# A change to a kernel

A Trainium2 kernel in raw Bass. Each change is traced through the code before it is run; then its result is given, and at the end why.

## The inputs

From the reference program:

~~~python
D_MODEL = 1024
BATCH = 1
SEQ = 512
DEPTH = 1
RET_HEADS = 4
RET_DK = 64
RET_DV = 128
RET_CHUNK = 128
DSA_HEADS = 8
DSA_KV_HEADS = 2
DSA_HD = 64
IDX_HEADS = 8
IDX_HD = 64
TOPK_MAX = 256
Q_BLOCK = 128
N_EXPERTS = 32
TOP_K = 4
D_EXPERT = D_MODEL
SWIGLU_LIMIT = 7.0
SWIGLU_ALPHA = 1.702
MOE_BLOCK = 128
EPS = 1e-6
RET_W = RET_HEADS * RET_DV
DSA_W = DSA_HEADS * DSA_HD
MIX_W = RET_W + DSA_W
IN_SPLITS = (RET_HEADS * RET_DK,
             RET_HEADS * RET_DK,
             RET_W,
             RET_W,
             DSA_HEADS * DSA_HD,
             DSA_KV_HEADS * DSA_HD,
             DSA_KV_HEADS * DSA_HD,
             IDX_HEADS * IDX_HD,
             IDX_HD,
             IDX_HEADS)
IN_COLS = sum(IN_SPLITS)
kernel_name = 'hybrid_retention_dsa_moe_layer'
_drawn_inputs = setup_inputs
def setup_inputs(seed: int = 0) -> dict:
    key = jax.random.key(seed)
    ks = jax.random.split(key, 16)
    f32 = jnp.float32
    def nrm(k, shape, scale):
        return jax.random.normal(k, shape, f32) * scale
    return {
        'x': nrm(ks[0], (BATCH, SEQ, D_MODEL), 1.0),
        'c': nrm(ks[1], (BATCH, D_MODEL), 1.0),
        'ada_w': nrm(ks[2], (DEPTH, D_MODEL, 6 * D_MODEL), 0.5 * D_MODEL ** -0.5),
        'ada_b': nrm(ks[3], (DEPTH, 6 * D_MODEL), 0.02),
        'norm1_g': 1.0 + nrm(ks[4], (DEPTH, D_MODEL), 0.02),
        'w_in': nrm(ks[5], (DEPTH, D_MODEL, IN_COLS), D_MODEL ** -0.5),
        'mix_scale': 1.0 + nrm(ks[6], (DEPTH, MIX_W), 0.02),
        'w_o': nrm(ks[7], (DEPTH, MIX_W, D_MODEL), MIX_W ** -0.5),
        'norm2_g': 1.0 + nrm(ks[8], (DEPTH, D_MODEL), 0.02),
        'router_w': nrm(ks[9], (DEPTH, D_MODEL, N_EXPERTS), D_MODEL ** -0.5),
        'router_b': nrm(ks[10], (DEPTH, N_EXPERTS), 0.01),
        'w_gu': nrm(ks[11], (DEPTH, N_EXPERTS, D_MODEL, 2 * D_EXPERT), D_MODEL ** -0.5),
        'b_gu': nrm(ks[12], (DEPTH, N_EXPERTS, 2 * D_EXPERT), 0.01),
        'w_down': nrm(ks[13], (DEPTH, N_EXPERTS, D_EXPERT, D_MODEL), D_EXPERT ** -0.5),
        'b_down': nrm(ks[14], (DEPTH, N_EXPERTS, D_MODEL), 0.01),
        'final_g': 1.0 + nrm(ks[15], (D_MODEL,), 0.02),
    }
def setup_inputs(seed=0):
    import zlib
    import numpy as np
    out = dict(_drawn_inputs(seed))
    spreads = {}
    factors = {'norm1_g': 3.105,
     'mix_scale': 6.937,
     'norm2_g': 11.527,
     'router_b': 21.462,
     'b_gu': 43.538,
     'b_down': 180.167,
     'final_g': 22.802}
    for name, (base, spread) in spreads.items():
        noise = np.random.default_rng([zlib.crc32(name.encode()), seed]).standard_normal(out[name].shape)
        drawn = base * np.exp(spread * noise) if base else spread * noise
        out[name] = __import__('jax').numpy.asarray(drawn.astype(out[name].dtype))
    for name, factor in factors.items():
        out[name] = (out[name] * factor).astype(out[name].dtype)
    return out
~~~

## The kernel

This version passes the check below. Parts that the changes do not touch are left out, as marked.

~~~python
import math
from contextlib import ExitStack
import numpy as np
import concourse.bass as bass
from concourse import mybir
ALU = mybir.AluOpType
ACT = mybir.ActivationFunctionType
AX = mybir.AxisListType
F32 = mybir.dt.float32
F32R = mybir.dt.float32r
BF16 = mybir.dt.bfloat16
I32 = mybir.dt.int32
U32 = mybir.dt.uint32
P = 128
D = 1024
S = 512
T = S // P
KD = D // P
EPS = 1e-6
RH, RDV = 4, 128
# ... lines 21 to 23 left out
E = 32
K = 4
# ... lines 26 to 37 left out
SLOT = 2048
SLOTS = 6
SEQUENCE = "A" * 8 + "WWWBBBWBWBBW" + "BWBBW" * 2 + "BBWBWB" + "OOOO"
LOAD_A, LOAD_W, LOAD_B, LOAD_O = [[n for n, m in enumerate(SEQUENCE) if m == which] for which in "AWBO"]
# ... lines 42 to 46 left out
AHEAD = 4
# ... lines 48 to 59 left out
A_M0 = A_RK + 2
A_RV = A_M0 + 1
# ... lines 62 to 78 stand in the diff
          w_gu, b_gu, w_down, b_down, final_g, out):
    x = x.rearrange("b s d -> (b s) d")
# ... lines 81 to 88 left out
    with ctx:
        def sb(name, shape, dt=F32):
            return ctx.enter_context(nc.sbuf_tensor(name, shape, dt))
        def sem(name):
            return ctx.enter_context(nc.semaphore(name))
# ... lines 94 to 99 stand in the diff
        area_at = nc.sbuf_base - 4 * AREA
        def view(at, *dims):
            n = int(np.prod(dims))
            assert at + n <= AREA, (at, dims)
            v = area[:, at:at + n]
            if len(dims) == 2:
                v = v.rearrange("p (a b) -> p a b", a=dims[0])
            if len(dims) == 3:
                v = v.rearrange("p (a b c) -> p a b c", a=dims[0], b=dims[1])
            return v
# ... lines 110 to 131 left out
        SC_AT = [None, 0, 256, 640]
        work = view(17824, 512)
        decay = view(15136, RH, S)
# ... lines 135 to 142 stand in the diff
        isl = view(5632, 2 * K, P)
        xg = view(16384, D)
        xgT = view(4608, KD, P)
        uc = view(11264, D)
        ys = view(12288, D)
        sg = view(13312, D)
        act = view(17408, D)
        g2_row = view(9216, D)
        fg_row = view(10240, D)
        b_raw = view(11264, 3 * D)
        b_part = view(14336, 3 * D // 2).bitcast(BF16)[0:96, :]
        ident = sb("ident", [P, P])
# ... lines 155 to 158 left out
        after = dist[:, P:2 * P]
# ... lines 160 to 165 left out
        vecT = sb("vecT", [P, 72])
# ... lines 167 to 170 left out
        modB = sb("modB", [P, 16])
        a1 = sb("a1", [P, KD])
        a2 = sb("a2", [P, KD])
        ss = sb("ss", [P, 16])
        rt = sb("rt", [P, 16])
        ri = sb("ri", [P, 16])
# ... lines 177 to 181 left out
        rb = sb("rb", [P, E])
# ... lines 183 to 197 left out
        with ExitStack() as projecting:
# ... lines 199 to 213 stand in the diff
        x_hi = sb("x_hi", [P, KD, P], F32R)
# ... lines 215 to 229 left out
        landed = [sem(f"landed{i}") for i in range(SLOTS)]
        raw_in = [sem(f"raw_in{i}") for i in range(SLOTS)]
        hi_ready, lo_ready, chunk_used = sem("hi_ready"), sem("lo_ready"), sem("chunk_used")
        xhi_ready, xlo_ready = sem("xhi_ready"), sem("xlo_ready")
        ada_used = sem("ada_used")
# ... lines 235 to 241 stand in the diff
        csig_ready = sem("csig_ready")
# ... lines 243 to 246 left out
        affine_ready = sem("affine_ready")
# ... lines 248 to 255 left out
        scales_ready = sem("scales_ready")
# ... lines 257 to 263 stand in the diff
        places_ready, places_used = sem("places_ready"), sem("places_used")
# ... lines 265 to 267 left out
        tables_ready, bias_in, bias_ready = sem("tables_ready"), sem("bias_in"), sem("bias_ready")
# ... lines 269 to 281 left out
        def slot(n):
            s = n % SLOTS
            return ring[:, s * SLOT:(s + 1) * SLOT]
# ... lines 285 to 298 left out
        def half_done(h):
# ... lines 300 to 303 left out
            if h < 20:
                return dve_full, D_RG + T
            return act_full, A_RV + T * ((h - 20) // 2 + 1)
        def abank(j):
            return bank[j % 3]
        def hbank(k):
            return bank[1 + k % 7]
        def dbank(j):
            return bank[3] if j == D_RG + T - 1 else bank[4 + j % 3]
        class Opening:
            def __init__(self, i):
                self.i, self.n0 = i, CHUNKS * i
# ... lines 316 to 319 left out
            def landed(self, c):
                s = self.raw_slot(c)
                return raw_in[s], 16 * ((self.n0 + c + 4) // SLOTS + (1 if s >= 4 else 0))
        class Later:
# ... lines 324 to 327 left out
            def raw_slot(self, c):
                return c % SLOTS
# ... lines 330 to 335 stand in the diff
        def half_cols(n):
            return slice((n % 2) * 512, (n % 2) * 512 + 512)
        block = ctx.enter_context(nc.Block())
        @block.sync
        def _(sp):
            sp.dma_start(cs[:], c.rearrange("o (p k) -> p (o k)", p=P)).then_inc(small_in, 16)
            sp.dma_start(vec_in[0:48, :], ada_b.rearrange("o (j p) -> (o j) p", p=P)).then_inc(small_in, 16)
            sp.dma_start(vec_in[48:56, :], norm1_g.rearrange("o (j p) -> (o j) p", p=P)).then_inc(small_in, 16)
            sp.dma_start(vec_in[56:64, :], norm2_g.rearrange("o (j p) -> (o j) p", p=P)).then_inc(small_in, 16)
            sp.dma_start(vec_in[64:72, :], mix_scale.rearrange("o (j p) -> (o j) p", p=P)).then_inc(small_in, 16)
            for t in range(T):
                sp.dma_start(xs[:, t, :], x[t * P:(t + 1) * P, :]).then_inc(x_in[t], 16)
            def load(n, dst, src):
                sp.dma_start(dst, src).then_inc(landed[n % SLOTS], 16)
# ... lines 350 to 353 left out
            def slot_free(n):
                which = SEQUENCE[n]
                if which == "A":
                    sp.wait_ge(ada_used, LOAD_A.index(n) + 1)
                elif which == "B":
                    sp.wait_ge(rest_used, LOAD_B.index(n) + 1)
                elif which == "W":
                    sp.wait_ge(w_lo_ready, 2 * LOAD_W.index(n) + 2)
            def w_in_load(i, n):
                if i == 0:
                    d = wcols(n, 136)
                    sp.dma_start(d[:, :, 0:64], win[:, :, 2816:2880]).then_inc(key_in, 16)
                    sp.dma_start(d[:, :, 64:128], win[:, :, 2816:2880]).then_inc(key_in, 16)
                    load(n, d[:, :, 128:136], win[:, :, 2880:2888])
                elif i in (4, 5):
                    d = wcols(n)
                    for a in range(2):
                        for b in range(2):
# ... lines 372 to 374 left out
                            if (a, b) == (1, 1):
                                q.then_inc(landed[n % SLOTS], 16)
# ... lines 377 to 395 left out
            def gu_chunk(period, c, e):
                s = period.raw_slot(c)
                sp.dma_start(raw(s), w_gu[e, c * P:(c + 1) * P, :]).then_inc(raw_in[s], 16)
            def down_chunk(period, c, q, e):
                s = period.raw_slot(c)
                src = w_down[e, 2 * q * P:(2 * q + 2) * P, :].rearrange("(p k) n -> p k n", k=2)
                sp.dma_start(raw(s).rearrange("p (k n) -> p k n", k=2), src).then_inc(raw_in[s], 16)
            def raw_free(period, c):
                sp.wait_ge(lo_ready, period.at(c) - (SLOTS - 1))
            def opening(i, e):
                period = Opening(i)
# ... lines 407 to 416 stand in the diff
            def steady(i, e, e_before):
# ... lines 418 to 433 left out
            sp.wait_ge(tables_ready, 1)
# ... lines 435 to 444 left out
            sp.wait_ge(all_scattered, 1)
            for t in range(T):
                sp.dma_start(xs[:, t, :], sum_dram[t * P:(t + 1) * P, :]).then_inc(y_in[t], 16)
            for n in range(2 * T):
                t, cols = n // 2, half_cols(n)
# ... lines 450 to 453 left out
        def _(pool):
            steps = [0]
            def done(ins):
                steps[0] += 1
                ins.then_inc(pool_step, 1)
                pool.wait_ge(pool_step, steps[0])
# ... lines 460 to 490 left out
            pool.wait_ge(dve_taken, D_RG + T)
# ... lines 492 to 506 left out
                               g_vals[32 * g:32 * g + 1, :]).then_inc(g_stored, 16)
# ... lines 508 to 521 stand in the diff
                pool.wait_ge(xn2_ready, t + 1)
                pool.dma_start(xn2_dram[t * P:(t + 1) * P, :], xn2[:, t, :]).then_inc(xn2_stored, 16)
# ... lines 524 to 529 stand in the diff
            last_sum = pool.to_reg(S + P - 1)
            def gather():
                pool.indirect_dma_start(out=xg, out_offset=None, in_=xn2_dram,
                                        in_offset=bass.IndirectOffsetOnAxis(ap=gidx[:, 0:1], axis=0),
                                        bounds_check=last_token, oob_is_err=False).then_inc(gathered, 16)
            def choose_bias(sel, at, ready):
                pool.tensor_copy(sel[:], hot96[:, at].broadcast_to((96, P))).then_inc(ready, 1)
# ... lines 537 to 604 left out
        def _(a):
            steps = [0]
            def done(ins):
                steps[0] += 1
                ins.then_inc(act_step, 1)
                a.wait_ge(act_step, steps[0])
            def copy(dst, src, scale=1.0):
                return nc.scalar.activation(dst, src, ACT.Copy, scale=scale)
            def affine(dst, src, scale, bias):
                return nc.scalar.activation(dst, src, ACT.Identity, scale=scale, bias=bias)
# ... lines 615 to 685 left out
            def rows_out_of_bank(half):
                a.wait_ge(rest_used, KD * (half + 1))
                copy(mrow[:, half, :], bank[7][:]).then_inc(mrow_ready, 1)
            def turned_rows(half):
                j = (A_M0, A_M1)[half]
                src = abank(j).rearrange("p (j g r) -> p g j r", j=4, r=32)[:, 2 - 2 * half:4 - 2 * half, :, 0]
# ... lines 692 to 699 left out
            def sigmoid_rg(t):
                a.wait_ge(dve_full, D_RG + t + 1)
                nc.scalar.activation(rsig[:, t, :], dbank(D_RG + t)[:], ACT.Sigmoid).then_inc(rgsig_ready, 1)
# ... lines 703 to 708 left out
            for c in range(2):
# ... lines 710 to 716 stand in the diff
                    done(nc.scalar.activation(sq[:, 0:P], b[:, n * P:(n + 1) * P], ACT.Square,
                                              accum_out=ss[:, n * RH + h:n * RH + h + 1]))
                copy(ro[:, :, h, :], b[:].rearrange("p (t e) -> p t e", t=T)).then_inc(ro_taken, 1)
# ... lines 720 to 728 left out
            def turned(i):
                q, t = divmod(i, T)
                a.wait_ge(turned_full, 2 * i + 1)
                if q >= 2:
                    a.wait_ge(values_full, q - 1)
# ... lines 734 to 736 left out
                copy(prT[:, 2 * (q % 2) + 1, 0:t + 1, t * P:(t + 1) * P],
                     bank[5][:, 0:(t + 1) * P].rearrange("p (m n) -> p m n", n=P)).then_inc(turned_odd, 1)
            def values_out(half):
# ... lines 740 to 752 stand in the diff
                    for k in range(RH):
                        retention_out(k)
                if TURN_LAG <= i < STEPS + TURN_LAG:
                    turned(i - TURN_LAG)
# ... lines 757 to 790 stand in the diff
                    a.wait_ge(xt_full, i * 2 + (half + 1))
                    for q in range(4):
                        k = 4 * half + q
                        last = affine(xgT[:, k, :], bank[6 + half][:, q * P:(q + 1) * P], a2[:, k:k + 1],
                                      modB[:, k:k + 1])
                    last.then_inc(xt_taken, 1)
                    a.wait_ge(xt_taken, i * 2 + (half + 1))
                    copy(x_hi[:, 4 * half:4 * half + 4, :], xgT[:, 4 * half:4 * half + 4, :]).then_inc(xhi_ready, 1)
# ... lines 799 to 806 left out
            first = 0
# ... lines 808 to 837 left out
            first = None
# ... lines 839 to 853 left out
        def _(pe):
            def free(j):
                if j >= 3:
                    pe.wait_ge(act_taken, j - 2)
            def dfree(j):
                if j >= 3 and j != D_RG + T - 1:
                    pe.wait_ge(dve_taken, j - 2)
            def have(n):
                pe.wait_ge(landed[n % SLOTS], 16 * (n // SLOTS + 1))
# ... lines 863 to 878 left out
            def rest_turned(half):
                j = (A_M0, A_M1)[half]
                pe.wait_ge(mrow_ready, 2 + half)
                free(j)
                for q in range(4):
                    mm = pe.transpose(abank(j)[:, q * P:(q + 1) * P], mrow[:, half, q * P:(q + 1) * P], ident[:])
                mm.then_inc(act_full, 1)
# ... lines 886 to 902 left out
            def exact(o, left_hi, left_lo, right_hi, right_lo, first, last):
                pe.matmul(o, left_hi, right_hi, start=first, stop=False)
                pe.matmul(o, left_hi, right_lo, start=False, stop=False)
                return pe.matmul(o, left_lo, right_hi, start=False, stop=last)
# ... lines 907 to 952 left out
            def by_token(o, h, t):
                pair, rows = slice(h % AHEAD, h % AHEAD + 2), slice(t * P, (t + 1) * P)
# ... lines 955 to 960 left out
            for c in range(2):
                rest_rows(LOAD_W[7 + c], LOAD_W[8 + c])
                pe.wait_ge(w_lo_ready, 16 + 2 * c + 2)
                for t in range(T):
                    mm = by_token(dbank(D_RG + t)[:, 256 * c:256 * c + 256], 16 + 2 * c, t)
                    if c == 1:
                        mm.then_inc(dve_full, 1)
                if c == 0:
                    mm.then_inc(rg_half, 1)
            for c in range(2):
                rest_rows(LOAD_W[9 + c], LOAD_W[10 + c])
                pe.wait_ge(w_lo_ready, 20 + 2 * c + 2)
                for t in range(T):
                    j = A_RV + c * T + t
                    free(j)
                    by_token(abank(j)[:, 0:256], 20 + 2 * c, t).then_inc(act_full, 1)
            rest_rows(LOAD_W[-1], len(SEQUENCE))
            pe.wait_ge(act_taken, A_RV + 2 * T)
            def ret_scores(h):
                lo = HD * (h % 2)
                for m in range(T):
                    j = D_RS + h * T + m
                    dfree(j)
                    pe.matmul(dbank(j)[:, 0:RS_W[m]], rkT[lo:lo + HD, h // 2, m * P:(m + 1) * P],
                              rqT[lo:lo + HD, h // 2, m * P:S], start=True, stop=True).then_inc(dve_full, 1)
            def ret_rows(h):
                b = bank[3 + 4 * (h % 2)]
                if h >= 2:
                    pe.wait_ge(ro_taken, h - 1)
                elif h == 1:
                    rest_turned(1)
                pe.wait_ge(dve_taken, D_RS + h * T + T)
                for n in range(T):
                    for m in range(n + 1):
                        at = RS_AT[m] + (n - m) * P
                        mm = pe.matmul(b[:, n * P:(n + 1) * P], rs[:, h % 2, at:at + P],
                                       rv[:, m, h * P:(h + 1) * P], start=(m == 0), stop=(m == n))
                mm.then_inc(ro_full, 1)
            ret_scores(0)
            ret_scores(1)
            ret_rows(0)
            ret_scores(2)
            ret_rows(1)
            ret_scores(3)
            ret_rows(2)
# ... lines 1006 to 1015 left out
            def turn_probs(i):
                t = i % T
                for b, taken in enumerate((turned_even, turned_odd)):
# ... lines 1019 to 1021 left out
                    for m in range(t + 1):
                        mm = pe.transpose(bank[4 + b][:, m * P:(m + 1) * P], pr[:, i % 4, b, m * P:(m + 1) * P],
                                          ident[:])
                    mm.then_inc(turned_full, 1)
            def values(q):
# ... lines 1027 to 1033 stand in the diff
                        mm = pe.matmul(bank[6 + b][at:at + HD, m * P:S], av[:, m, b * HD:(b + 1) * HD],
                                       prT[:, 2 * (q % 2) + b, m, m * P:S], start=(m == 0), stop=(m == T - 1))
# ... lines 1036 to 1042 stand in the diff
            pe.wait_ge(act_taken, A_RV + 2 * T)
            pe.wait_ge(ro_taken, RH)
            pe.wait_ge(dve_taken, D_RS + T * RH)
            for i in range(STEPS + VALUE_LAG):
                if i < STEPS:
                    logits(i)
                if i == STEPS:
                    pe.wait_ge(logits_taken, 2 * STEPS)
                    pe.wait_ge(ret_ready, T * RH)
                    for k in range(RH):
                        turn_retention(k)
                if TURN_LAG <= i < STEPS + TURN_LAG:
# ... lines 1055 to 1092 stand in the diff
                pe.wait_ge(hot_ready, t + 1)
                j = D_[f"c{t}"]
                dfree(j)
# ... lines 1096 to 1098 left out
                mm.then_inc(dve_full, 1)
            def places(t):
                pe.wait_ge(places_ready, t + 1)
                for k in range(K):
                    n = (t % 2) * K + k
                    mm = pe.matmul(bank[7][:, 0:P], isl[:, n, :], isq[:, n, :], start=(t == 0 and k == 0),
# ... lines 1105 to 1110 stand in the diff
            turn_rows(0)
            mixed(2, 0)
# ... lines 1113 to 1131 left out
            pe.transpose(bank[1][:, 0:P], tabT, ident[:]).then_inc(table_full, 1)
# ... lines 1133 to 1151 left out
            def gate_up(period):
# ... lines 1153 to 1161 left out
                for c in range(GU):
                    pe.wait_ge(lo_ready, period.at(c) + 1)
                    for b in range(4):
                        cols = slice(b * 512, b * 512 + 512)
# ... lines 1166 to 1170 left out
            def down(period, c0):
# ... lines 1172 to 1179 left out
                for n in range(DN):
                    c = c0 + n
                    pe.wait_ge(lo_ready, period.at(c) + 1)
                    for k in range(2):
                        kk = 2 * n + k
                        for q in range(2):
                            cols = slice(k * D + q * 512, k * D + q * 512 + 512)
# ... lines 1187 to 1233 left out
        def _(v):
            steps = [0]
            def done(ins):
                steps[0] += 1
                ins.then_inc(dve_step, 1)
                v.wait_ge(dve_step, steps[0])
            tt, ts, stt = nc.vector.tensor_tensor, nc.vector.tensor_scalar, nc.vector.scalar_tensor_tensor
# ... lines 1241 to 1289 left out
            def act_rest(i):
                for half in range(2):
                    v.wait_ge(ahi_ready, i * 2 + (half - 1))
                    at = slice(4 * half, 4 * half + 4)
                    tt(act_lo[:, at, :], bank[6 + half].rearrange("p (k n) -> p k n", k=4),
                       act_hi[:, at, :].bitcast(F32), ALU.subtract).then_inc(alo_ready, 1)
# ... lines 1296 to 1313 left out
            for t in range(T):
                v.wait_ge(rgsig_ready, t + 1)
                tt(rgs[:, t, :], dbank(D_RG + t)[:], rsig[:, t, :], ALU.mult).then_inc(dve_taken, 1)
            def gate_rows():
                v.wait_ge(g_bias_in, 64)
                v.wait_ge(mrow_ready, 3)
# ... lines 1320 to 1327 stand in the diff
                    v.wait_ge(ro_full, h - 1)
                for m in range(T):
                    j = D_RS + h * T + m
                    v.wait_ge(dve_full, j + 1)
                    tt(rs[:, h % 2, RS_AT[m]:RS_AT[m] + RS_W[m]], dbank(j)[:, 0:RS_W[m]],
                       decay[:, h, 0:RS_W[m]], ALU.mult).then_inc(dve_taken, 1)
# ... lines 1334 to 1345 left out
            def normalised(i):
# ... lines 1347 to 1350 left out
                for b in range(2):
                    p = pr[:, i % 4, b, 0:w]
                    ts(p, p, pinv[:, i % 4, b:b + 1], None, ALU.mult).then_inc(norm_ready, 1)
            v.wait_ge(act_taken, A_M1 + 1)
            done(tt(modB[:], modB[:], vecT[:, 24:40], ALU.add))
# ... lines 1356 to 1361 stand in the diff
                    biased(i)
                if i == RET_FROM:
                    v.wait_ge(ro_summed, 1)
                    done(nc.vector.reciprocal(ri[:], rt[:]))
                for r in range(2 * (i - RET_FROM), 2 * (i - RET_FROM) + 2):
                    if 0 <= r < T * RH:
                        o = rgs[:, r // RH, (r % RH) * P:(r % RH + 1) * P]
                        stt(out=o, in0=ro[:, r // RH, r % RH, :], scalar=ri[:, r:r + 1], in1=o,
# ... lines 1370 to 1375 stand in the diff
                o = xs[:, t, q * 512:(q + 1) * 512]
                v.wait_ge(dve_full, j + 1)
                tt(tmp, dbank(j)[:], g_row[:, q * 512:(q + 1) * 512], ALU.mult).then_inc(dve_taken, 1)
                v.wait_ge(dve_taken, j + 1)
                tt(o, o, tmp, ALU.add).then_inc(x2_ready, 1)
                v.wait_ge(x2_ready, 2 * t + q + 1)
            def inverse(t):
                v.wait_ge(rms_root, 2 + t)
                nc.vector.reciprocal(ri[:, t:t + 1], rt[:, t:t + 1]).then_inc(rms_inv, 1)
# ... lines 1385 to 1391 stand in the diff
                done(nc.vector.tensor_copy(idxf[:, t * K:(t + 1) * K], idx8[:, t, 0:K]))
                o = hot[:, t * K:(t + 1) * K, :]
                done(tt(o, iota_p[:, 0:E].unsqueeze(1).broadcast_to((P, K, E)),
                        idxf[:, t * K:(t + 1) * K].unsqueeze(2).broadcast_to((P, K, E)), ALU.is_equal))
                nc.vector.tensor_reduce(hot32[:, t, :], o.rearrange("p k e -> p e k"), AX.X,
                                        ALU.add).then_inc(hot_ready, 1)
            def place(t):
                c4 = slice(t * K, (t + 1) * K)
                j = D_[f"c{t}"]
                v.wait_ge(dve_full, j + 1)
                tt(hotC, hot[:, c4, :], dbank(j)[:, 0:E].unsqueeze(1).broadcast_to((P, K, E)),
                   ALU.mult).then_inc(dve_taken, 1)
                v.wait_ge(dve_taken, j + 1)
# ... lines 1405 to 1415 left out
                at = (t % 2) * K
                tt(isq[:, at:at + K, :], iota_p.unsqueeze(1).broadcast_to((P, K, P)),
                   blk[:, c4].unsqueeze(2).broadcast_to((P, K, P)), ALU.is_equal)
                for k in range(K):
# ... lines 1420 to 1443 stand in the diff
            residual(3, 0)
# ... lines 1445 to 1474 left out
            ts(sel16[:], iota_p[:, 0:16], pos[:, 0:1], flag[:, 0:1], ALU.is_equal, ALU.mult).then_inc(table_in, 1)
            tt(dgate[:], top8[:, :, 0:K], top8[:, :, 0:1].broadcast_to((P, T, K)), ALU.subtract).then_inc(gate_diff, 1)
            lo(Opening(0), 1)
            v.wait_ge(table_full, 3)
            done(nc.vector.tensor_copy(dstf[:, E:48], bank[4][:, 0:16]))
# ... lines 1480 to 1486 stand in the diff
            v.wait_ge(gate_exp, 1)
            done(nc.vector.tensor_reduce(ss[:, 0:T], gates[:], AX.X, ALU.add))
            done(nc.vector.reciprocal(ri[:, 0:T], ss[:, 0:T]))
            tt(gates[:], gates[:], ri[:, 0:T].unsqueeze(2).broadcast_to((P, T, K)), ALU.mult).then_inc(gates_ready, 1)
            v.wait_ge(last_rows_in, 32)
            def clip(i, full):
                v.wait_ge(chunk_used, full)
                ts(uc, banks[:, 1024:2048], LIMIT + 1.0, 1.0 - LIMIT, ALU.min, ALU.max).then_inc(up_ready, 1)
            def swiglu(i):
                v.wait_ge(up_ready, i + 1)
                v.wait_ge(glu_ready, i + 1)
                stt(out=act, in0=sg, scalar=GLU_TOP, in1=uc, op0=ALU.min, op1=ALU.mult).then_inc(act_ready, 1)
            def rows_out(i, full):
# ... lines 1500 to 1503 left out
                stt(out=ys, in0=banks[:, 2048:3072], scalar=gate, in1=g2_row, op0=ALU.mult,
                    op1=ALU.mult).then_inc(y_ready, 1)
# ... lines 1506 to 1571 left out
~~~

## The check

Each version is built for the chip and then run in the instruction-level simulator with its race detector on. The run must end, and the outputs must be finite and agree with the reference within bounds. A version can fail by a data race, a semaphore race, a deadlock, NaN or inf, wrong values, a read of memory that it has not written, or a refusal by the build. The simulator fills memory that was never written with NaN and refuses most reads of bytes that still belong to an earlier tile.

## Change 1, to the kernel above

~~~diff
--- before.py
+++ after.py
@@ -62,17 +62,20 @@
 A_M1 = A_RV + 2 * T
 A_MIX = A_M1 + 1
 A_H2 = A_MIX + RH
+NOT_TAKEN = RH
 D_RG = 0
 D_RS = D_RG + T
 D_WO = D_RS + T * RH
-AFTER_MIX = [f"o{t}{q}" for t in range(T - 1) for q in range(2)] + ["l0", "o30", "c0", "l1", "o31"]
+AFTER_MIX = ["o00", "rb"] + [f"o{t}{q}" for t in range(T - 1) for q in range(2)][1:] + ["l0", "o30", "c0", "l1", "o31"]
 AFTER_MIX += ["c1", "l2", "l3", "c2", "c3"]
+MIX_ORDER = [0, 1, 2, 3, 4, 6, 5, 7]
 D_ = {name: D_WO + n for n, name in enumerate(AFTER_MIX)}
 W_HALVES = 24
 PAIRS = [(q, 4 + (q ^ 1)) for q in range(4)]
 STEPS = 4 * T
 TURN_LAG, VALUE_LAG = 3, 5
 RET_FROM = 5
+WO_AT = [5, 9]
 SPLIT_EVERY = 3
 H_DVE = 5
 def build(nc, x, c, ada_w, ada_b, norm1_g, w_in, mix_scale, w_o, norm2_g, router_w, router_b,
@@ -94,6 +97,7 @@
         banks = ctx.enter_context(nc.psum_tensor("bank", [P, 4096], F32))
         bank = [banks[:, 512 * i:512 * i + 512] for i in range(8)]
         ring = sb("ring", [P, SLOTS * SLOT])
+        ring_r = nc.alloc_sbuf_tensor_at("ring_r", [P, SLOTS * SLOT], F32R, offset=nc.sbuf_base - 4 * SLOTS * SLOT)
         xs = sb("xs", [P, T, D])
         AREA = 18440
         area = sb("area", [P, AREA])
@@ -135,8 +139,8 @@
         rsig = view(9760, T, S)
         sq = view(17184, 512)
         g_row = view(17408, D)
-        tmp = view(7168, 512)
-        xn2 = view(0, T, D)
+        tmp = view(8704, 512)
+        x2T = view(6656, 2, KD * P).rearrange("p b (k n) -> p b k n", k=KD)
         rw = view(4096, KD, E)
         lgt = view(4352, T, E)
         isq = view(4608, 2 * K, P)
@@ -199,15 +203,20 @@
             w_hi = projecting.enter_context(nc.sbuf_tensor("w_hi", [P, AHEAD, HALF], F32R))
             w_lo = projecting.enter_context(nc.sbuf_tensor("w_lo", [P, AHEAD, HALF], F32R))
         prT = nc.alloc_sbuf_tensor_at("prT", [P, 4, T, S], F32, offset=-(-nc.sbuf_base // 32) * 32)
+        xn2 = nc.alloc_sbuf_tensor_at("xn2", [P, T, D], F32, offset=-(-nc.sbuf_base // 32) * 32 + 8 * SLOT)
         e_hi = sb("e_hi", [P, PARTS, SLOT], F32R)
         e_lo_at = [nc.sbuf_base, nc.sbuf_base + 4 * SLOT, area_at, area_at + 4 * SLOT]
         e_lo = [nc.alloc_sbuf_tensor_at(f"e_lo{n}", [P, SLOT], F32R, offset=at) for n, at in enumerate(e_lo_at)]
+        wo_hi2, wo_hi3 = [nc.alloc_sbuf_tensor_at(f"wo_hi{n}", [P, SLOT], F32R, offset=area_at + 4 * at)
+                          for n, at in ((2, 15136), (3, 0))]
         act_hi = nc.alloc_sbuf_tensor_at("act_hi", [P, KD, P], F32R, offset=area_at + 4 * 5632)
         act_lo = nc.alloc_sbuf_tensor_at("act_lo", [P, KD, P], F32R, offset=area_at + 4 * 6656)
         with ExitStack() as first:
             h_lo = first.enter_context(nc.sbuf_tensor("h_lo", [P, KD, S], F32R))
             h_hi = first.enter_context(nc.sbuf_tensor("h_hi", [P, KD, S], F32R))
+        mix_lo = nc.alloc_sbuf_tensor_at("mix_lo", [P, KD, S], F32R, offset=-(-nc.sbuf_base // 32) * 32)
         ring_more = sb("ring_more", [P, 2 * SLOT])
+        mix_hi = nc.alloc_sbuf_tensor_at("mix_hi", [P, KD, S], F32R, offset=-(-nc.sbuf_base // 32) * 32)
         with ExitStack() as second:
             hT = second.enter_context(nc.sbuf_tensor("hT", [P, KD, S], F32))
             ro = hT[:, 0:4, :].rearrange("p t (h e) -> p t h e", h=RH)
@@ -235,7 +244,9 @@
         silu_ready, rest_used, mrow_ready = sem("silu_ready"), sem("rest_used"), sem("mrow_ready")
         g_ready = sem("g_ready")
         w_hi_ready, w_lo_ready, rg_half = sem("w_hi_ready"), sem("w_lo_ready"), sem("rg_half")
-        wo_used = sem("wo_used")
+        wo_used, wo_hi_ready, wo_lo_ready = sem("wo_used"), sem("wo_hi_ready"), sem("wo_lo_ready")
+        mix_hi_ready, mix_lo_ready = sem("mix_hi_ready"), sem("mix_lo_ready")
+        rw_ready = sem("rw_ready")
         act_full, act_taken = sem("act_full"), sem("act_taken")
         dve_full, dve_taken = sem("dve_full"), sem("dve_taken")
         dve_step, act_step, pool_step = sem("dve_step"), sem("act_step"), sem("pool_step")
@@ -257,7 +268,7 @@
         logits_full, logits_taken, prob_ready = sem("logits_full"), sem("logits_taken"), sem("prob_ready")
         inv_ready, norm_ready, turned_full = sem("inv_ready"), sem("norm_ready"), sem("turned_full")
         turned_even, turned_odd = sem("turned_even"), sem("turned_odd")
-        values_full, values_taken = sem("values_full"), sem("values_taken")
+        values_full = sem("values_full")
         x2_ready, xn2_ready, xn2_stored = sem("x2_ready"), sem("xn2_ready"), sem("xn2_stored")
         router_in = sem("router_in")
         hot_ready = sem("hot_ready")
@@ -330,6 +341,8 @@
             def landed(self, c):
                 s = c % SLOTS
                 return raw_in[s], self.i * 32 + 16 * (c // SLOTS + (1 if s >= 4 else 0))
+        wo_hi = [ring_r[:, 4 * SLOT:5 * SLOT], ring_r[:, 5 * SLOT:6 * SLOT], wo_hi2[:], wo_hi3[:]]
+        wo_lo = [ring_r[:, n * SLOT:(n + 1) * SLOT] for n in range(4)]
         def rows_of(t):
             rows = ring[:, t * K * D:(t + 1) * K * D] if t < T - 1 else ring_more[:]
             return rows.rearrange("p (k d) -> p k d", k=K)
@@ -407,10 +420,8 @@
                 for c in range(GU):
                     if i > 0 or c >= SLOTS:
                         raw_free(period, c)
-                    elif c == 0:
-                        sp.wait_ge(rest_used, 2 * KD)
-                    elif 2 <= c < 5:
-                        sp.wait_ge(wo_used, c - 1)
+                    elif c < 5:
+                        sp.wait_ge(wo_used, (1, 2, 1, 2, 3)[c])
                     elif c == 5:
                         sp.wait_ge(dve_full, D_["o31"] + 1)
                     gu_chunk(period, c, e)
@@ -508,14 +519,12 @@
             pool.wait_ge(g_stored, 64)
             pool.wait_ge(ro_taken, RH)
             pool.dma_start(g_row, g_dram[0].partition_broadcast(P)).then_inc(g1_in, 16)
-            pool.wait_ge(act_taken, A_MIX + RH)
-            pool.wait_ge(values_taken, 4)
+            pool.wait_ge(mix_lo_ready, KD)
             pool.dma_start(rw, router_w.rearrange("(k p) e -> p k e", p=P)).then_inc(router_in, 16)
             pool.dma_start(rb[:], router_b[0].partition_broadcast(P)).then_inc(router_in, 16)
             for j in range(3):
                 pool.dma_start(b_raw[32 * j:32 * j + 32, 0:2048], b_gu).then_inc(bias_in, 16)
                 pool.dma_start(b_raw[32 * j:32 * j + 32, 2048:3072], b_down).then_inc(bias_in, 16)
-            done(nc.gpsimd.memset(xg, 0.0))
             pool.dma_start(g2_row, g_dram[1].partition_broadcast(P)).then_inc(last_rows_in, 16)
             pool.dma_start(fg_row, final_g.partition_broadcast(P)).then_inc(last_rows_in, 16)
             for t in range(T):
@@ -524,6 +533,8 @@
                 pool.wait_ge(x2_ready, 2 * t + 2)
                 pool.dma_start(sum_dram[t * P:(t + 1) * P, :], xs[:, t, :]).then_inc(sum_stored, 16)
             pool.dma_start(sum_dram[S:S + P, :], xs[:, 0, :]).then_inc(sum_stored, 16)
+            pool.wait_ge(dve_full, D_["o31"] + 1)
+            done(nc.gpsimd.memset(xg, 0.0))
             pool.wait_ge(xn2_stored, 16 * T)
             pool.wait_ge(lists_ready, 1)
             last_token, last_row = pool.to_reg(S - 1), pool.to_reg(S * K - 1)
@@ -710,7 +721,18 @@
                 for t in range(T):
                     take(A_RV + c * T + t, rv[:, t, 256 * c:256 * c + 256], 1.0, abank(A_RV + c * T + t)[:, 0:256])
             rows_out_of_bank(1)
+            def wo_hi_part(n):
+                r = LOAD_O[n]
+                a.wait_ge(landed[r % SLOTS], 16 * (r // SLOTS + 1))
+                if n == 0:
+                    a.wait_ge(w_lo_ready, W_HALVES)
+                    a.wait_ge(rest_used, 2 * KD)
+                if n == 2:
+                    a.wait_ge(dve_taken, D_RS + T * RH)
+                copy(wo_hi[n], slot(r)).then_inc(wo_hi_ready, 1)
             for h in range(RH):
+                if h in (2, 3):
+                    wo_hi_part(h - 2)
                 b = bank[3 + 4 * (h % 2)]
                 a.wait_ge(ro_full, h + 1)
                 for n in range(T):
@@ -740,13 +762,15 @@
                 a.wait_ge(values_full, 2 * half + 2)
                 for n in range(2):
                     k = 4 + 2 * n + half
-                    copy(hT[:, k, :], bank[6 + n][:], vecT[:, 64 + k:65 + k]).then_inc(values_taken, 1)
+                    copy(mix_hi[:, k, :], bank[6 + n][:], vecT[:, 64 + k:65 + k]).then_inc(mix_hi_ready, 1)
             def retention_out(k):
                 j = A_MIX + k
                 a.wait_ge(act_full, j + 1)
-                copy(hT[:, k, :], abank(j)[:], vecT[:, 64 + k:65 + k]).then_inc(act_taken, 1)
+                copy(mix_hi[:, k, :], abank(j)[:], vecT[:, 64 + k:65 + k]).then_inc(mix_hi_ready, 1)
             nc.scalar.activation(rt[:], ss[:], ACT.Sqrt, scale=1.0 / RDV, bias=epsc[:]).then_inc(ro_summed, 1)
             for i in range(STEPS + VALUE_LAG):
+                if i in WO_AT:
+                    wo_hi_part(2 + WO_AT.index(i))
                 if i < STEPS:
                     probs(i)
                 if i == STEPS:
@@ -757,34 +781,40 @@
                 if i - VALUE_LAG == 2 * T:
                     values_out(0)
             values_out(1)
-            def normal(t):
+            def root(t):
                 a.wait_ge(x2_ready, 2 * t + 2)
                 done(nc.scalar.activation(xn2[:, t, :], xs[:, t, :], ACT.Square, accum_out=ss[:, t:t + 1]))
                 nc.scalar.activation(rt[:, t:t + 1], ss[:, t:t + 1], ACT.Sqrt, scale=1.0 / D,
                                      bias=epsc[:]).then_inc(rms_root, 1)
+            def normal(t):
                 a.wait_ge(rms_inv, 2 + t)
                 copy(xn2[:, t, :], xs[:, t, :], ri[:, t:t + 1]).then_inc(xn2_ready, 1)
-            def h2(t):
+            def turned_rows_out(t):
+                if t >= 2:
+                    a.wait_ge(dve_full, D_[f"l{t - 2}"] + 1)
                 for half in range(2):
                     j = A_H2 + 2 * t + half
                     a.wait_ge(act_full, j + 1)
-                    for q in range(4):
-                        k = 4 * half + q
-                        last = affine(hT[:, k, t * P:(t + 1) * P], abank(j)[:, q * P:(q + 1) * P], a2[:, k:k + 1],
-                                      modB[:, k:k + 1])
-                    last.then_inc(act_taken, 1)
+                    copy(x2T[:, t % 2, 4 * half:4 * half + 4, :],
+                         abank(j)[:].rearrange("p (k n) -> p k n", k=4)).then_inc(act_taken, 1)
+            root(0)
             normal(0)
+            turned_rows_out(0)
+            root(1)
             normal(1)
-            h2(0)
-            h2(1)
+            turned_rows_out(1)
+            root(2)
             normal(2)
-            h2(2)
+            turned_rows_out(2)
+            root(3)
+            turned_rows_out(3)
             normal(3)
-            h2(3)
             def hi(period, c):
                 a.wait_ge(*period.landed(c))
                 if period.i is not first or c >= PARTS:
                     a.wait_ge(chunk_used, period.at(c) - (PARTS - 1))
+                if period.i is first and c == 2:
+                    a.wait_ge(xn2_stored, 16 * T)
                 copy(e_hi[:, c % PARTS, :], raw(period.raw_slot(c))).then_inc(hi_ready, 1)
             def x_parts(i):
                 for half in range(2):
@@ -1027,7 +1057,8 @@
                 pe.wait_ge(turned_even, T * q + T)
                 pe.wait_ge(turned_odd, T * q + T)
                 if q == 2:
-                    pe.wait_ge(values_taken, 2)
+                    pe.wait_ge(mix_hi_ready, 2)
+                    pe.wait_ge(mix_lo_ready, 2)
                 for m in range(T):
                     for b, h in enumerate(PAIRS[q]):
                         at = HD * (h % 2)
@@ -1036,7 +1067,9 @@
                 mm.then_inc(values_full, 1)
             def turn_retention(k):
                 j = A_MIX + k
-                free(j)
+                if k == RH - 1:
+                    pe.wait_ge(mix_hi_ready, 3)
+                    pe.wait_ge(mix_lo_ready, 3)
                 for t in range(T):
                     mm = pe.transpose(abank(j)[:, t * P:(t + 1) * P], rgs[:, t, k * P:(k + 1) * P], ident[:])
                 mm.then_inc(act_full, 1)
@@ -1055,38 +1088,46 @@
                     turn_probs(i - TURN_LAG)
                 if i >= VALUE_LAG and (i - VALUE_LAG) % T == T - 1:
                     values((i - VALUE_LAG) // T)
-            pe.wait_ge(act_taken, A_MIX + RH)
-            pe.wait_ge(values_taken, 4)
             def mixed(t, q):
                 j = D_[f"o{t}{q}"]
                 dfree(j)
-                for k in range(KD):
-                    n = LOAD_O[k // 2]
-                    if (t, q) == (0, 0) and k % 2 == 0:
-                        have(n)
-                    w = slot(n).rearrange("p (k n) -> p k n", k=2)
-                    mm = pe.matmul(dbank(j)[:], hT[:, k, t * P:(t + 1) * P], w[:, k % 2, q * 512:(q + 1) * 512],
-                                   start=(k == 0), stop=(k == KD - 1))
-                    if (t, q) == (T - 1, 1) and k % 2 == 1 and k < KD - 1:
+                for n, k in enumerate(MIX_ORDER):
+                    if (t, q) == (0, 0):
+                        pe.wait_ge(mix_lo_ready, (6, 6, 6, 6, 6, 6, 8, 8)[n])
+                        pe.wait_ge(wo_lo_ready, k // 2 + 1)
+                    rows, cols = slice(t * P, (t + 1) * P), slice((k % 2) * D + q * 512, (k % 2) * D + q * 512 + 512)
+                    mm = exact(dbank(j)[:], mix_hi[:, k, rows], mix_lo[:, k, rows], wo_hi[k // 2][:, cols],
+                               wo_lo[k // 2][:, cols], n == 0, n == KD - 1)
+                    if (t, q) == (T - 1, 1) and k in (1, 3, 5):
                         mm.then_inc(wo_used, 1)
                 mm.then_inc(dve_full, 1)
+            def router_bias():
+                pe.wait_ge(router_in, 32)
+                pe.wait_ge(affine_ready, 2)
+                j = D_["rb"]
+                dfree(j)
+                for k in range(KD):
+                    mm = pe.matmul(dbank(j)[:, 0:E], modB[:, k:k + 1].broadcast_to((P, P)), rw[:, k, :],
+                                   start=(k == 0), stop=(k == KD - 1))
+                mm.then_inc(dve_full, 1)
             def turn_rows(t):
-                pe.wait_ge(xn2_ready, t + 1)
+                pe.wait_ge(x2_ready, 2 * t + 2)
                 for half in range(2):
                     j = A_H2 + 2 * t + half
-                    free(j)
+                    if j >= A_H2 + 3:
+                        pe.wait_ge(act_taken, j - 2 - NOT_TAKEN)
                     for q in range(4):
                         at = (4 * half + q) * P
-                        mm = pe.transpose(abank(j)[:, q * P:(q + 1) * P], xn2[:, t, at:at + P], ident[:])
+                        mm = pe.transpose(abank(j)[:, q * P:(q + 1) * P], xs[:, t, at:at + P], ident[:])
                     mm.then_inc(act_full, 1)
             def router_logits(t):
-                pe.wait_ge(act_taken, A_H2 + 2 * t + 2)
+                pe.wait_ge(act_taken, A_H2 - NOT_TAKEN + 2 * t + 2)
                 if t == 0:
-                    pe.wait_ge(router_in, 32)
+                    pe.wait_ge(rw_ready, 2)
                 j = D_[f"l{t}"]
                 dfree(j)
                 for k in range(KD):
-                    mm = pe.matmul(dbank(j)[:, 0:E], hT[:, k, t * P:(t + 1) * P], rw[:, k, :],
+                    mm = pe.matmul(dbank(j)[:, 0:E], x2T[:, t % 2, k, :], rw[:, k, :],
                                    start=(k == 0), stop=(k == KD - 1))
                 mm.then_inc(dve_full, 1)
             def counts(t):
@@ -1105,6 +1146,7 @@
                                    stop=(t == T - 1 and k == K - 1))
                 mm.then_inc(places_used, 1)
             mixed(0, 0)
+            router_bias()
             mixed(0, 1)
             mixed(1, 0)
             mixed(1, 1)
@@ -1320,8 +1362,13 @@
                 for half in range(2):
                     at = slice(64 * half, 64 * half + 64)
                     tt(g_vals[at, :], mrow[at, half, :], g_vals[at, :], ALU.add).then_inc(g_ready, 1)
+            def wo_lo_part(n):
+                v.wait_ge(wo_hi_ready, n + 1)
+                tt(wo_lo[n], slot(LOAD_O[n]), wo_hi[n].bitcast(F32), ALU.subtract).then_inc(wo_lo_ready, 1)
             v.wait_ge(decay_ready, RH)
             for h in range(RH):
+                if h >= 2:
+                    wo_lo_part(h - 2)
                 if h == 2:
                     gate_rows()
                 if h >= 2:
@@ -1356,6 +1403,10 @@
             stt(out=a2[:], in0=modB[:, 8:16], scalar=1.0, in1=vecT[:, 56:64], op0=ALU.add,
                 op1=ALU.mult).then_inc(affine_ready, 1)
             v.wait_ge(g_stored, 64)
+            def mix_rest(n, k, src):
+                v.wait_ge(mix_hi_ready, n + 1)
+                stt(out=mix_lo[:, k, :], in0=src, scalar=vecT[:, 64 + k:65 + k], in1=mix_hi[:, k, :].bitcast(F32),
+                    op0=ALU.mult, op1=ALU.subtract).then_inc(mix_lo_ready, 1)
             v.wait_ge(ro_full, RH)
             for i in range(STEPS + TURN_LAG):
                 if i < STEPS:
@@ -1370,6 +1421,17 @@
                             op0=ALU.mult, op1=ALU.mult).then_inc(ret_ready, 1)
                 if 1 <= i < STEPS + 1:
                     normalised(i - 1)
+                if i - 1 in WO_AT:
+                    wo_lo_part(2 + WO_AT.index(i - 1))
+                if i == STEPS:
+                    mix_rest(2, 0, abank(A_MIX)[:])
+                if i - VALUE_LAG == 2 * T:
+                    mix_rest(0, 4, bank[6][:])
+                    mix_rest(1, 6, bank[7][:])
+            for k in range(1, RH):
+                mix_rest(2 + k, k, abank(A_MIX + k)[:])
+            mix_rest(6, 5, bank[6][:])
+            mix_rest(7, 7, bank[7][:])
             v.wait_ge(g1_in, 16)
             def residual(t, q):
                 j = D_[f"o{t}{q}"]
@@ -1385,7 +1447,8 @@
             def choose(t):
                 j = D_[f"l{t}"]
                 v.wait_ge(dve_full, j + 1)
-                tt(lgt[:, t, :], dbank(j)[:, 0:E], rb[:], ALU.add).then_inc(dve_taken, 1)
+                stt(out=lgt[:, t, :], in0=dbank(j)[:, 0:E], scalar=ri[:, t:t + 1], in1=rb[:], op0=ALU.mult,
+                    op1=ALU.add).then_inc(dve_taken, 1)
                 v.wait_ge(dve_taken, j + 1)
                 done(nc.vector.max(top8[:, t, :], lgt[:, t, :]))
                 done(nc.vector.max_index(idx8[:, t, :], top8[:, t, :], lgt[:, t, :]))
@@ -1420,24 +1483,36 @@
                     n = t * K + k
                     last = ts(isl[:, at + k, :], iota_p, rank[:, n:n + 1], tok4[:, n:n + 1], ALU.is_equal, ALU.mult)
                 last.then_inc(places_ready, 1)
-            def bias_parts():
-                v.wait_ge(bias_in, 16 * 6)
-                done(ts(b_raw[0:96, 1024:2048], b_raw[0:96, 1024:2048], 1.0, None, ALU.add))
-                done(nc.vector.tensor_copy(b_part, b_raw[0:96, :]))
-                done(tt(b_raw[0:96, :], b_raw[0:96, :], b_part, ALU.subtract))
-                done(nc.vector.tensor_copy(b_part[32:64, :], b_raw[32:64, :]))
-                done(nc.vector.tensor_copy(b_part[64:96, :], b_raw[64:96, :]))
-                done(tt(b_raw[64:96, :], b_raw[64:96, :], b_part[64:96, :], ALU.subtract))
-                nc.vector.tensor_copy(b_part[64:96, :], b_raw[64:96, :]).then_inc(bias_ready, 1)
+            def bias_part(n):
+                if n == 0:
+                    v.wait_ge(bias_in, 16 * 6)
+                    done(ts(b_raw[0:96, 1024:2048], b_raw[0:96, 1024:2048], 1.0, None, ALU.add))
+                    done(nc.vector.tensor_copy(b_part, b_raw[0:96, :]))
+                elif n == 1:
+                    done(tt(b_raw[0:96, :], b_raw[0:96, :], b_part, ALU.subtract))
+                elif n == 2:
+                    done(nc.vector.tensor_copy(b_part[32:64, :], b_raw[32:64, :]))
+                    done(nc.vector.tensor_copy(b_part[64:96, :], b_raw[64:96, :]))
+                else:
+                    done(tt(b_raw[64:96, :], b_raw[64:96, :], b_part[64:96, :], ALU.subtract))
+                    nc.vector.tensor_copy(b_part[64:96, :], b_raw[64:96, :]).then_inc(bias_ready, 1)
             residual(0, 0)
+            j = D_["rb"]
+            v.wait_ge(dve_full, j + 1)
+            tt(rb[:], rb[:], dbank(j)[:, 0:E], ALU.add).then_inc(dve_taken, 1)
+            v.wait_ge(dve_taken, j + 1)
+            tt(rw, rw, a2[:].unsqueeze(2).broadcast_to((P, KD, E)), ALU.mult).then_inc(rw_ready, 2)
             residual(0, 1)
+            bias_part(0)
             inverse(0)
             residual(1, 0)
+            bias_part(1)
             residual(1, 1)
+            bias_part(2)
             inverse(1)
-            bias_parts()
             v.wait_ge(late_consts, 1)
             residual(2, 0)
+            bias_part(3)
             residual(2, 1)
             choose(0)
             inverse(2)
@@ -1480,7 +1555,7 @@
             done(nc.vector.tensor_copy(hot96[:, E:48], bank[5][0:96, 0:16]))
             done(nc.vector.tensor_copy(over_i[:], bank[4][0:1, 32:49]))
             lists(E, 48).then_inc(tables_ready, 1)
-            v.wait_ge(xn2_stored, 16 * T)
+            v.wait_ge(dve_full, D_["o31"] + 1)
             lo(Opening(0), 2)
             lo(Opening(0), 3)
             x_rest(0)
~~~

### Trace

1. The diff, hunk by hunk.
 - Constants: `NOT_TAKEN = 4`, `"rb"` put into `AFTER_MIX`, `MIX_ORDER`, `WO_AT`.
 - `ring_r`: an F32R alias of the ring.
 - `tmp` moves to area 8704; `x2T` at 6656 is new; `xn2` leaves the area.
 - `xn2` goes to the prT base plus 8*SLOT bytes. `wo_hi2`/`wo_hi3` go to area 15136 and 0. `mix_lo` and `mix_hi` are new aliases.
 - Semaphores `wo_hi_ready`, `wo_lo_ready`, `mix_hi_ready`, `mix_lo_ready`, `rw_ready` are added; `values_taken` goes.
 - Sync: the first expert chunks wait on `wo_used`. Pool: waits `mix_lo_ready` 8, and the memset of `xg` moves later.
 - ACT: `wo_hi_part`, outputs to `mix_hi`, `root` split from `normal`, `turned_rows_out`.
 - PE: `values`, `turn_retention`, `mixed` (three matmuls per k), `router_bias`, `turn_rows`, `router_logits`.
 - DVE: `wo_lo_part`, `mix_rest`, a new `choose`, `bias_part` in four pieces, and the scaling of `rw`.

2. Output weights. The length of `SEQUENCE` is 8+12+10+6+4 = 40, so LOAD_O is 36..39, in slots 0..3. `wo_lo[n]` is slot n, so DVE subtracts in place over its own source, after `wo_hi_ready` n+1, when ACT has read it. `wo_hi[0]` and `wo_hi[1]` are slots 4 and 5, last filled by loads 34 (W) and 35 (B). ACT waits `w_lo_ready` 24 and `rest_used` 16, which cover both. `wo_hi2` covers area 15136..17184, exactly `decay`; `a.wait_ge(dve_taken, D_RS + T * RH)` follows its last read. What lies at area 0..2048 for `wo_hi3` is in omitted lines, so that place stays undecided.

3. Can the new waits close a cycle? ACT produces `mix_hi_ready` as follows: `values_out(0)` at i = 13 gives 1 and 2 (k = 4, 6); at i = 16 `retention_out(0..3)` gives 3..6; `values_out(1)` gives 7 and 8 (k = 5, 7). DVE runs `mix_rest(0,4)` and `mix_rest(1,6)` at i = 13, `mix_rest(2,0)` at i = 16, then n = 3, 4, 5 and finally n = 6, 7. PE at i = 16 needs `mix_hi_ready` 3 and `mix_lo_ready` 3 before k = 3. Those need only `act_full` for k = 0, which PE has already issued. `values(2)`, also at i = 16, needs 2 and 2. No cycle shows.

4. Banks of `turn_retention`. `abank(j)` is bank[j % 3], so k = 3 reuses the bank of k = 0. The third count of both semaphores is exactly k = 0's copy and its rest. For k = 0..2 the wait `pe.wait_ge(logits_taken, 2 * STEPS)` stands before. This closes.

5. Banks of the values. `bank[6 + b]` receives q = 0, 1, is read for k = 4 and 6, then receives q = 2, 3. Before q = 2 PE waits 2 and 2, so both readers have finished. After q = 3, bank 6 holds k = 5 and bank 7 holds k = 7. Their readers are `copy(mix_hi[:, k, :], bank[6 + n][:], ...)` on ACT (counts 7 and 8) and `mix_rest(6, 5, bank[6][:])` and `mix_rest(7, 7, bank[7][:])` on DVE.

6. Which bank does `mixed(0, 0)` write? D_RS = 4, D_WO = 4 + 16 = 20, and `"o00"` is still first, so j = 20. `dbank(20)` is bank[4 + 20 % 3] = bank[6], since 20 is not D_RG + T - 1 = 3. This is the bank that holds k = 5's values. What orders its first matmul? The removed lines are `pe.wait_ge(act_taken, A_MIX + RH)` and `pe.wait_ge(values_taken, 4)`; the latter covered ACT's read of bank 6. What remains:
 - `dfree(20)` waits `dve_taken` 18, which a retention score read reaches.
 - n = 0, k = 0 waits `mix_lo_ready` 6, and that count is reached by `mix_rest(5, 3, ...)`, before n = 6.
 - `wo_lo_ready` 1 comes long before.
 The first `exact` then has start=True into bank 6. The wait for 8 comes only at n = 6 of `MIX_ORDER`, after eighteen matmuls into bank 6.

7. Can another path supply the order? `values(3)` is issued at i = 20, the last trip, directly before `mixed(0, 0)`. ACT can only begin `values_out(1)` after `values_full` 4, which that very `values(3)` raises. DVE's `mix_rest(6, ...)` needs `mix_hi_ready` 7, later still. The count of 6 depends only on `values_out(0)`'s copies and retention copies 0..3, whose transposes PE has issued by i = 16. No wait on PE between `values(3)` and the first `mixed` matmul depends on ACT's or DVE's read of bank 6. So a PE write and an ACT read, then a DVE read, of the same PSUM bytes are unordered. The Trainium skill's PSUM page says that two engines on the same bank and quadrant at once raise a collision and are not arbitrated. The tile spans all 128 partitions, so every quadrant is shared. Where PE gets ahead, the k = 5 values are also overwritten.

8. The rest, briefly. `rb` is j = 21, bank 4; DVE takes o00, rb, o01 in the order PE issues them. `router_bias` reads the unscaled `rw`, and DVE scales `rw` only after `dve_full` for rb; `router_logits(0)` waits `rw_ready` 2. The logits become ri times x2 times (a2*rw), plus rb plus modB*rw, which matches the old affine form.

9. `turn_rows`: the first three j follow `mixed(0,0)`'s wait for 8, which covers all reads of banks 0..2; later ones use `act_taken` less NOT_TAKEN = 4, matching the four lost increments. `x2T` has two buffers, and `turned_rows_out(t)` for t >= 2 waits for l(t-2). `tmp` at 8704..9216 begins where `x2T` ends and stops where `g2_row` begins. `xn2` covers 4096 floats from two SLOTs past the prT base. If `e_hi` shares that base, these are its parts 2 and 3, and `hi` at c = 2 waits `xn2_stored` 64.

10. `wo_used` rises at k = 1, 3, 5 of the last `mixed`. Chunks 0..4 wait 1, 2, 1, 2, 3, and chunk 5 waits for o31. If the raw slots of the opening map to ring slots 4, 5, 0, 1, 2, 3, that agrees with wo_hi[0], wo_hi[1] and wo_lo[0..3]. Each increment is on a matmul, and matmuls complete in order.

11. Weighing. Space grows little, since the new tensors are aliases, and each printed operand looks legal. The fault of steps 6 and 7 holds on every schedule as a missing order: bank 6 is written by `mixed(0, 0)` while ACT and DVE still have to read k = 5 from it. The race detector should report it there, before any output can be compared. `wo_hi3` at area 0 remains a lesser uncertainty, in omitted lines. The forecast is a data race on PSUM bank 6.

Verdict before the run: it fails with a data race (chance of passing: 4 in 100).

### Result

The version deadlocked.

~~~text
DeadlockException: Deadlock detected!
simulate(): machine quiescent with 20 timeline(s) still parked — deadlock:
  Core 0: ACT waits for PE, PE waits for DVE, DVE waits for ACT.
  The program has branches, so an instruction said to be still to come may never run.
  Core 0: ACT is stuck at I-1163 (Activation, kernel.py:623): act_full (Sem141) is 36 and must be >= 37. PE I-2879 (Matmult, kernel.py:914) would add 1, but comes 5 instructions after I-2873, where PE is stuck; 12 more instructions would add to it.
  Core 0: PE is stuck at I-2873
~~~

## Trying a fix

ACT lacks `act_full` 37: the last transpose of `rest_turned(1)` gives it, and 12 later additions are four for `A_MIX` and eight for `A_H2`, so A_M1 is 36. PE's I-2873, before it, is likely the last score of `ret_scores(2)`: j = 15 needs `dve_taken` 13, head 2's first read. The added `wo_lo_part(0)` holds DVE before that read for `wo_hi_ready` 1, which ACT gives only after `ro_full` 2. Head 3 repeats the cycle at `dve_taken` 17. DVE must therefore read all scores first; ACT's order stays. Two further faults are mended: bank 6 (steps 6 and 7) needs `mix_lo_ready` 7; and `b_part`, 14336 to 15872, overlaps `wo_hi2` from 15136, so `bias_part` must follow o31.

~~~diff
--- before.py
+++ after.py
@@ -1094,5 +1094,5 @@
                 for n, k in enumerate(MIX_ORDER):
                     if (t, q) == (0, 0):
-                        pe.wait_ge(mix_lo_ready, (6, 6, 6, 6, 6, 6, 8, 8)[n])
+                        pe.wait_ge(mix_lo_ready, (7, 7, 7, 7, 7, 7, 8, 8)[n])
                         pe.wait_ge(wo_lo_ready, k // 2 + 1)
                     rows, cols = slice(t * P, (t + 1) * P), slice((k % 2) * D + q * 512, (k % 2) * D + q * 512 + 512)
@@ -1368,6 +1368,4 @@
             v.wait_ge(decay_ready, RH)
             for h in range(RH):
-                if h >= 2:
-                    wo_lo_part(h - 2)
                 if h == 2:
                     gate_rows()
@@ -1408,4 +1406,6 @@
                 stt(out=mix_lo[:, k, :], in0=src, scalar=vecT[:, 64 + k:65 + k], in1=mix_hi[:, k, :].bitcast(F32),
                     op0=ALU.mult, op1=ALU.subtract).then_inc(mix_lo_ready, 1)
+            for n in range(2):
+                wo_lo_part(n)
             v.wait_ge(ro_full, RH)
             for i in range(STEPS + TURN_LAG):
@@ -1504,14 +1504,10 @@
             tt(rw, rw, a2[:].unsqueeze(2).broadcast_to((P, KD, E)), ALU.mult).then_inc(rw_ready, 2)
             residual(0, 1)
-            bias_part(0)
             inverse(0)
             residual(1, 0)
-            bias_part(1)
             residual(1, 1)
-            bias_part(2)
             inverse(1)
             v.wait_ge(late_consts, 1)
             residual(2, 0)
-            bias_part(3)
             residual(2, 1)
             choose(0)
@@ -1550,4 +1546,7 @@
             ts(sel16[:], iota_p[:, 0:16], pos[:, 0:1], flag[:, 0:1], ALU.is_equal, ALU.mult).then_inc(table_in, 1)
             tt(dgate[:], top8[:, :, 0:K], top8[:, :, 0:1].broadcast_to((P, T, K)), ALU.subtract).then_inc(gate_diff, 1)
+            v.wait_ge(dve_full, D_["o31"] + 1)
+            for n in range(4):
+                bias_part(n)
             lo(Opening(0), 1)
             v.wait_ge(table_full, 3)
~~~

DVE now reads every retention score before it waits for ACT's weight copies, so PE can finish `ret_rows`. Count 7 follows both reads of bank 6, and `b_part` is written only after the last use of `wo_hi2`. New risks are a left-out wait for `bias_ready` ahead of the tables, or a left-out reuse of `b_raw`. The unseen tenants of area 0, under `wo_hi3`, and of the memory under `mix_lo` weigh more, so the odds are about even. Chance of passing: 52 in 100.

The patched version passed the check.

The run confirms that the deadlock is gone; it was not run on a chip. Moving the two `wo_lo_part` calls is a cure. No run tested the bank 6 and `bias_part` edits alone. The wait for 7 gives up starting `mixed(0, 0)` before bank 6 is read; `o00` in bank 4 or 5 would keep that. The late calls give up the spreading of `bias_part`. The sentence "DVE must therefore read all scores first" is stricter than the cycle asks: `wo_lo_part(0)` must follow only head 2's first read and could stand ahead of head 3's, while `wo_lo_part(1)` could come right after head 3's. That I-2873 is a score matmul stays likely; the cycle follows from the printed lines without that number.

## Why change 1 failed

The deciding rule comes from the code: each queue stands at its wait until the count arrives, so no wait may need, directly or through other queues, an instruction that stands behind it in its own queue. Before the change, DVE's loop over heads took the scores with no wait for a weight copy by ACT. The Trainium skill's page on debugging hangs names unsatisfiable semaphore waits as a cause, so a chip would hang too (not run).

The trace in hindsight. Step 2 quoted the wait for `wo_hi_ready` n+1 and asked only about the bytes. Step 3 looked for a cycle only in the later loop over i, so its "No cycle shows" is false for the change as a whole. No step set `if h in (2, 3): wo_hi_part(h - 2)` on ACT against `if h >= 2: wo_lo_part(h - 2)` on DVE and against PE's order `ret_scores(2)`, `ret_rows(1)`. Printed code was enough.

The fault of steps 6 and 7 on bank 6 follows from the code but lies after the deadlock, so no run showed it; step 11 was wrong to rank it first. The patched version orders it with the wait for `mix_lo_ready` 7.

Step 2 also missed that `wo_hi2` (15136 to 17184) overlaps `b_part` (14336 to 15872). In the failing version `bias_part(0)` writes there, with nothing ordering it after the later `mixed` reads; the patched version puts it after o31.

To carry over. When a change puts a wait on another engine ahead of a consumer in an existing loop, write out each queue's order for that trip and check that the producer's increment does not itself need, directly or through another engine, a later instruction of the waiting engine.
